# A change to a kernel

A Trainium2 kernel in raw Bass. Each change is traced through the code before it is run; then its result is given, and at the end why.

## The inputs

From the reference program:

~~~python
D_MODEL = 1024
BATCH = 1
SEQ = 512
DEPTH = 2
N_MIXERS = 2
N_HGRN_LAYERS = (DEPTH + 1) // 2
N_ATTN_LAYERS = DEPTH // 2
HGRN_EXPAND = 128
HGRN_HEADS = D_MODEL // HGRN_EXPAND
HGRN_KEY_DIM = HGRN_EXPAND
HGRN_VAL_DIM = D_MODEL // HGRN_HEADS
HGRN_QK_WIDTH = HGRN_HEADS * HGRN_KEY_DIM
HGRN_V_WIDTH = HGRN_HEADS * HGRN_VAL_DIM
HGRN_IN_WIDTH = 2 * HGRN_QK_WIDTH + 2 * HGRN_V_WIDTH
HGRN_CHUNK = 64
ATTN_HEAD_DIM = 128
DILATED_GROUPS = ((128, 1), (512, 4), (2048, 16))
HEADS_PER_GROUP = 4
N_GROUPS = len(DILATED_GROUPS)
ATTN_HEADS = HEADS_PER_GROUP * N_GROUPS
ATTN_WIDTH = ATTN_HEADS * ATTN_HEAD_DIM
ROPE_THETA = 10000.0
D_FF = ((8 * D_MODEL // 3 + 255) // 256) * 256
NORM_EPS = 1e-6
DEPTH_2 = 1
D_RNN = D_MODEL
RG_HEADS = 4
RG_BLOCK = D_RNN // RG_HEADS
RG_C = 8.0
CONV4_WIDTH = 4
D_CONV = D_MODEL
CONV3_WIDTH = 3
D_FF_2 = ((8 * D_MODEL + 3 * 256 - 1) // (3 * 256)) * 256
PLE_DIM = 256
EPS = 1e-6
W_IN = sum(IN_SPLITS)
_drawn_inputs = setup_inputs
def setup_inputs(seed=0):
    out = dict(first_inputs(seed))
    for name, value in second_inputs(seed + 1).items():
        if name != "x":
            out[name + "_2"] = value
    return out
def setup_inputs(seed=0):
    import zlib
    import numpy as np
    out = dict(_drawn_inputs(seed))
    spreads = {}
    factors = {'hgrn_out_norm': 3.08,
     'b_rg_r_2': 61.482,
     'b_rg_i_2': 32.893,
     'g_ple_2': 7.301,
     'norm_ffn': 3.586,
     'attn_w_qkv': 3.229,
     'attn_w_out': 3.226}
    for name, (base, spread) in spreads.items():
        noise = np.random.default_rng([zlib.crc32(name.encode()), seed]).standard_normal(out[name].shape)
        drawn = base * np.exp(spread * noise) if base else spread * noise
        out[name] = __import__('jax').numpy.asarray(drawn.astype(out[name].dtype))
    for name, factor in factors.items():
        out[name] = (out[name] * factor).astype(out[name].dtype)
    return out
~~~

## The kernel

This version passes the check below. Parts that the changes do not touch are left out, as marked.

~~~python
from contextlib import ExitStack
import itertools
import numpy as np
import concourse.bass as bass
from concourse import mybir
F32 = mybir.dt.float32
F32R = mybir.dt.float32r
U8 = mybir.dt.uint8
ALU = mybir.AluOpType
ACT = mybir.ActivationFunctionType
AX_X = mybir.AxisListType.X
P = 128
HP = P // 2
S = 512
DM = 1024
KC = DM // P
DFF = 2816
FT = DFF // P
TT = S // P
HG = 8
AH = 12
GH = 4
PLE = 256
PANEL = 2048
HALF = PANEL // KC
LEAST_BLOCK = 16
CUT = 32
LEVELS = (64, 32, 16, 8, 4, 2, 1)
EPS = 1e-6
ATT_SCALE = 128 ** -0.5
MASKED = -1e30
RG_C = 8.0
V_NORM = 0
V_LB = V_NORM + 9 * KC
V_HG = V_LB + 3 * KC
V_C4W = V_HG + 1
V_C4B = V_C4W + 4 * KC
V_BR = V_C4B + KC
V_BI = V_BR + KC
V_LAM = V_BI + KC
V_C3W = V_LAM + KC
V_ALL = V_C3W + 3 * KC
def panel_plan():
    at, first = 0, {}
    for name, n in (("f", 4), ("q", 4), ("i", 4), ("g", 4), ("hgrn_out", 4),
                    ("up0", FT), ("down0", 12),
                    ("a0", 6), ("a1", 4), ("a2", 4), ("v1", 2), ("v2", 2), ("attn_out", 8),
                    ("up1", FT), ("down1", 12),
                    ("rx", 4), ("cx", 8), ("rg", 2), ("bg", 8), ("yg", 8), ("rg_out", 4),
                    ("up2", FT), ("down2", 12), ("ple", 1), ("gate", 4)):
        first[name] = at
        at += n
    first["end"] = at
    return first
def group_plan():
    at, first = 0, {}
    for name, n in (("f", 4), ("q", 4), ("i", 4), ("g", 4), ("hgrn_out", 4),
                    ("up0", FT), ("down0", 4),
                    ("a0", 6), ("a1", 4), ("a2", 4), ("v1", 2), ("v2", 2), ("attn_out", 4),
                    ("up1", FT), ("down1", 4),
                    ("rx", 4), ("cx", 8), ("rg", 8), ("bg", 8), ("yg", 8), ("rg_out", 4),
                    ("up2", FT), ("down2", 4), ("ple", 4), ("gate", 4)):
        first[name] = at
        at += n
    return first
SQ0 = [KC * m for m in range(5)] + [KC * (m + 1) for m in range(5, 8)]
GAIN = [V_NORM + KC * m for m in range(5)] + [V_NORM + KC * (m + 1) for m in range(5, 8)]
TWIN = 4
HALVED = 4
WARM = 10
def splits_before(m):
    return m - 1 + (m > TWIN)
PAN = panel_plan()
GRP = group_plan()
PAIRS = HG // 2
STEPS = len(LEVELS) + 1
def mixer_order():
    f, q, i, g = PAN["f"], PAN["q"], PAN["i"], PAN["g"]
    order = [f, q, i, i + 1, i + 2, i + 3]
    for k in range(1, PAIRS):
        order += [f + k, q + k, g + k - 1]
    return order + [g + PAIRS - 1]
MIX = mixer_order()
HOUT = len(MIX)
LATE_HEADS = 5
TWO_LEVELS = 2
LEVEL_SLICES = ((0, 4, 3, 3, 3, 3, 3, 5), (0, 3, 3, 3, 3, 4, 3, 5), (0, 4, 3, 3, 3, 3, 2, 3), (0, 3, 2, 3, 2, 2, 2, 1))
HEAD_STEPS = {1: ((0, 0),), 2: ((0, 1),), 3: ((0, 2),), 4: ((0, 3), (1, 0)), 5: ((1, 1),), 6: ((1, 2),), 7: ((1, 3),)}
SLICES_BEFORE = [0] + list(itertools.accumulate(n for row in LEVEL_SLICES for n in row))
def at_f(p):
    return 6 + 3 * (p - 1) if p else 0
def at_q(p):
    return at_f(p) + 1
def at_g(p):
    return 8 + 3 * p if p < PAIRS - 1 else HOUT - 1
class Chain:
    def __init__(self, eng, sem):
        self.eng, self.sem, self.base, self.k, self.i, self.per = eng, sem, 0, 0, None, 0
    def now(self):
        return self.base + self.k if self.i is None else self.per * self.i + (self.base + self.k)
    def step(self, ins):
        ins.then_inc(self.sem, 1)
        self.k += 1
    def settle(self):
        self.eng.wait_ge(self.sem, self.now())
    def link(self, ins):
        self.step(ins)
        self.settle()
    def enter(self, i, per):
        self.base += self.k
        self.k, self.i, self.per = 0, i, per
    def leave(self, n):
        assert self.k == self.per, f"{self.k} steps in the body, {self.per} stated"
        self.base += self.per * n
        self.k, self.i = 0, None
FIRST_CUTS = (0, 1, 2, 4, 6, KC)
FIRST_PIECES = list(zip(FIRST_CUTS, FIRST_CUTS[1:]))
FAC_LO = 32
ROWS = 2 * CUT + GH
def row_of(hd):
    return CUT * (hd // GH) + hd % GH
def build(nc, wall, x_t, p_t, vecs_d, ident_d, cs_d, lmask_d, amask_d, sel_d, out_t):
    with ExitStack() as ctx:
        UNIT = 4 * S
        def sb(name, shape, dt=F32):
            return ctx.enter_context(nc.sbuf_tensor(name, shape, dt))
        def sem(name):
            return ctx.enter_context(nc.semaphore(name))
        h = sb("h", [P, KC, S])
        raw = sb("raw", [P, 2, PANEL])
        w_hi = sb("w_hi", [P, 2, PANEL], F32R)
        w_lo = sb("w_lo", [P, 2, PANEL], F32R)
        sq = sb("sq", [P, 2, S])
        region = {"un": (nc.sbuf_base + 31) // 32 * 32, "sq": (nc.sbuf_base + 31) // 32 * 32 - 2 * UNIT}
        un = sb("un", [P, 2, S])
        ssq = sb("ssq", [P, S])
        region["ssq2"] = (nc.sbuf_base + 31) // 32 * 32
        ssq2 = sb("ssq2", [P, S])
        rstd2 = sb("rstd2", [P, S])
        rstd = sb("rstd", [P, S])
        rcol = sb("rcol", [P, 2 * TT])
        ones_r = sb("ones_r", [P, P], F32R)
        ones = ones_r[:].bitcast(F32)
        ident = sb("ident", [P, P])
        vecs = sb("vecs", [P, V_ALL])
        eps = sb("eps", [P, 1])
        lb = sb("lb", [P, 6, KC])
        spl = sb("spl", [P, 6, KC])
        lmask = sb("lmask", [P, len(LEVELS) + 1, P], U8)
        amask = sb("amask", [P, 4, P])
        region["sel"] = (nc.sbuf_base + 31) // 32 * 32
        sel = sb("sel", [P, GH, P])
        cols = sb("cols", [P, 8, TT])
        k_endt, state = (t[:, 0:3 * P].rearrange("p (c d) -> p c d", d=P) for t in (ssq, ssq2))
        mst, lst = (t[:, 0:ROWS * TT].rearrange("p (g n) -> p g n", n=TT) for t in (ssq2, rstd2))
        sb("pad", [P, 16 + 2 * AH * TT])
        region["u"] = (nc.sbuf_base + 31) // 32 * 32
        sb("region_u", [P, 2 * KC * S])
        region["a"] = (nc.sbuf_base + 31) // 32 * 32
        sb("region_a", [P, 2 * FT * S])
        def place(name, where, unit, shape, dt=F32):
            return nc.alloc_sbuf_tensor_at(name, shape, dt, offset=region[where] + int(unit * UNIT))
        u_hi = place("u_hi", "u", 0, [P, KC, S], F32R)
        u_lo = place("u_lo", "u", KC, [P, KC, S], F32R)
        act_hi = place("act_hi", "a", 0, [P, FT, S], F32R)
        act_lo = place("act_lo", "a", FT, [P, FT, S], F32R)
        o_hi = place("o_hi", "a", 0, [P, HG, S], F32R)
        forget = place("forget", "a", 6, [P, 2 * S])
        o_lo = place("o_lo", "a", 8, [P, HG, S], F32R)
        query = place("query", "a", 14, [P, 2 * S])
        q_dec = [place(f"q_dec{e}", "a", 16 + 2 * e, [P, 2 * S]) for e in range(2)]
        key = [place(f"key{e}", "a", 20 + 2 * e, [P, 2 * S]) for e in range(2)]
        decay = [place(f"decay{e}", "a", 24 + 2 * e, [P, 2 * S]) for e in range(2)]
        val = place("val", "a", 28, [P, TT, DM])
        gate = place("gate", "a", 36, [P, 4, S])
        scores_of_pair = [place(f"score_pair{e}", "a", 40 + 2 * e, [P, 2 * S]) for e in range(2)]
        key_next = place("key_next", "a", 4, [P, 2 * S])
        q_next = place("q_next", "a", 12, [P, 2 * S])
        scores = [scores_of_pair[n // 2][:, (n % 2) * S:(n % 2 + 1) * S] for n in range(4)]
        lmask_f = place("lmask_f", "a", 41, [P, len(LEVELS) + 1, P])
        first_raw = [place(f"first_raw{p}", "a", 16 + 20 * p, [P, PANEL]) for p in range(2)]
        first_whi = [place(f"first_whi{p}", "a", 28 - 28 * p, [P, PANEL], F32R) for p in range(2)]
        first_wlo = [place(f"first_wlo{p}", "a", 32 - 24 * p, [P, PANEL], F32R) for p in range(2)]
        first_sq = place("first_sq", "a", 20, [P, KC, S])
        aqk = place("aqk", "a", 0, [P, 2 * AH, S])
        av = place("av", "a", 24, [P, 3, TT, S])
        o_raw = place("o_raw", "a", 0, [P, AH, S])
        ao_hi = place("ao_hi", "a", 12, [P, AH, S], F32R)
        ao_lo = place("ao_lo", "a", 24, [P, AH, S], F32R)
        cs = place("cs", "a", 36, [P, 2, S])
        rot = place("rot", "a", 38, [P, 2, S])
        s_ab = [place("s_a", "a", 40, [P, TT, P]), place("s_b", "a", 41, [P, TT, P])]
        av_moved = [place(f"av_moved{n}", *(("un", n - 2) if n // 2 else ("a", 42 + n)), [P, S]) for n in range(TT)]
        pt_a = place("pt_a", "a", 42, [P, TT, P])
        pt_b = place("pt_b", "a", 43, [P, TT, P])
        sel_r = place("sel_r", "sel", 0, [P, GH, P], F32R)
        erow = place("erow", "a", 12, [GH, 3, S])
        fac = place("fac", "a", 36, [P, 3, S], F32R)
        trow = place("trow", "a", 39, [GH, S])
        x4 = place("x4", "a", 0, [P, KC, S])
        x4_hi = place("x4_hi", "a", 8, [P, KC, S], F32R)
        x4_lo = place("x4_lo", "a", 16, [P, KC, S], F32R)
        rr = place("rr", "a", 24, [P, KC, S])
        cc = place("cc", "a", 32, [P, KC, S])
        m2 = place("m2", "a", 8, [P, KC, S])
        m_hi = place("m_hi", "a", 8, [P, KC, S], F32R)
        m_lo = place("m_lo", "a", 16, [P, KC, S], F32R)
        asq = place("asq", "a", 40, [P, 2, S])
        gel = place("gel", "a", 42, [P, 2, S])
        side = place("side", "a", 0, [P, KC, S])
        late_gate = place("late_gate", "a", 8, [P, S // 2])[:]
        sq8 = place("sq8", "a", 16, [P, KC, S])
        sum_hi = [place(f"sum_hi{a}", where, 0, [P, S], F32R) for a, where in enumerate(("sq", "un"))]
        sum_lo = [place(f"sum_lo{a}", where, 1, [P, S], F32R) for a, where in enumerate(("sq", "un"))]
        kept_hi = place("kept_hi", "a", 24, [P, 2, P], F32R)
        kept_lo = place("kept_lo", "a", 25, [P, 2, P], F32R)
        p_hi = place("p_hi", "ssq2", 0, [P, 2, S], F32R)
        p_lo = place("p_lo", "un", 0, [P, 2, S], F32R)
        PB = [ctx.enter_context(nc.psum_tensor(f"bank{i}", [P, S], F32)) for i in range(8)]
        MS = PB[4]
        def pair(g):
            return PB[2 * (g % 2)], PB[2 * (g % 2) + 1]
        def token_bank(n_th, t):
            return PB[6 + t] if n_th == 0 and t < 2 else PB[(2, 3, 6, 7)[t]] if n_th == 2 else PB[t]
        raw_loaded = [sem("raw_loaded0"), sem("raw_loaded1")]
        x_loaded = [sem(f"x_loaded{j}") for j in range(KC // 2)]
        vecs_loaded = sem("vecs_loaded")
        p_loaded = sem("p_loaded")
        const_loaded = sem("const_loaded")
        cs_loaded = sem("cs_loaded")
        out_stored = sem("out_stored")
        hi_ready = sem("hi_ready")
        lo_ready = sem("lo_ready")
        panel_done = sem("panel_done")
        group_free = sem("group_free")
        consts_ready = sem("consts_ready")
        waits_apart = sem("waits_apart")
        act_chain = sem("act_chain")
        dve_chain = sem("dve_chain")
        masks_ready = sem("masks_ready")
        h_ready = sem("h_ready")
        sq_ready = sem("sq_ready")
        sum_added = sem("sum_added")
        sum_turned = sem("sum_turned")
        sum_folded = sem("sum_folded")
        sum_upper = sem("sum_upper")
        sum_split = sem("sum_split")
        ms_ready = sem("ms_ready")
        columns_done = sem("columns_done")
        columns_scaled = sem("columns_scaled")
        rstd_ready = sem("rstd_ready")
        gains_joined = sem("gains_joined")
        first_loaded = [[sem(f"first_loaded{p}_{n}") for n in range(len(FIRST_PIECES))] for p in range(2)]
        x0_loaded = sem("x0_loaded")
        first_hi = sem("first_hi")
        first_lo = sem("first_lo")
        out_lo = sem("out_lo")
        osq_upper = sem("osq_upper")
        osq_split = sem("osq_split")
        o_made = sem("o_made")
        ohi_made = sem("ohi_made")
        uhi_ready = sem("uhi_ready")
        u_ready = sem("u_ready")
        sgin_ready = sem("sgin_ready")
        sg_ready = sem("sg_ready")
        r4_ready = sem("r4_ready")
        t5_ready = sem("t5_ready")
        r5_ready = sem("r5_ready")
        fin_ready = sem("fin_ready")
        qin_ready = sem("qin_ready")
        gin_ready = sem("gin_ready")
        query_ready = sem("query_ready")
        gate_ready = sem("gate_ready")
        forget_ready = sem("forget_ready")
        key_ready = sem("key_ready")
        tok_done = sem("tok_done")
        pin_ready = sem("pin_ready")
        bin_ready = sem("bin_ready")
        yin_ready = sem("yin_ready")
        act_ready = sem("act_ready")
        fsig_ready = sem("fsig_ready")
        lev_done = sem("lev_done")
        lev_free = sem("lev_free")
        first_dec = sem("first_dec")
        qdec_ready = sem("qdec_ready")
        qnext_ready = sem("qnext_ready")
# ... lines 287 to 360 left out
        def turn_of(m, a):
            return (un if m == TWIN and a == 0 else sq)[0:HP, 1, :]
        def wait_apart(eng, s, value):
            eng.wait_ge(s, value)
            eng.sem_inc(waits_apart, 1)
        def vec(first, j):
            return vecs[:, first + j:first + j + 1]
        def vec_i(first, i, step, s):
            return vecs[:, bass.ds(i * step + (first + s), 1)]
        def span_of(l):
            return 1 << (l - 1)
# ... lines 372 to 377 left out
        def halves_of(t, l):
            m = span_of(l)
            b = t.rearrange("p (n c) -> p n c", c=2 * m)
            return b[:, :, 0:m], b[:, :, m:2 * m]
        def later_half(t, l):
            m = span_of(l)
            return t.rearrange("p (a n c) -> p a n c", a=2 * TT, c=2 * m)[:, :, :, m:2 * m]
        def levels_at(p, l):
            if p >= TWO_LEVELS or l < 2 or p == 0 and l < 4:
                return (l,)
            return (l - 1, l) if l % 2 else ()
        def ahead(p, l):
            return l > 1 and l % 2 and l in levels_at(p, l) and len(levels_at(p, l)) == 2
        def next_at(p, l):
            return (STEPS // 2 - 1) * p + l // 2 - 1
        def quarters_of(t, l):
            b = t.rearrange("p (n c) -> p n c", c=4 * span_of(l))
            return [b[:, :, k * span_of(l):(k + 1) * span_of(l)] for k in range(4)]
        def level_mask(l):
            m = span_of(l)
            t = lmask[:, LEVELS.index(m), :].rearrange("p (a n c) -> p a n c", a=1, c=2 * m)[:, :, :, m:2 * m]
            return t.to_broadcast([P, 2 * TT, P // (2 * m), m])
        def beside_rows(m, b, odd):
            return slice(2 * m * b + m * odd, 2 * m * b + m * odd + m)
        def level_bank(l):
            return PB[5 + l % 2]
        def ends_of(p, l):
            t = decay_at(p, l).rearrange("p (n two) -> p n two", two=2)
            to = [P, S // span_of(l), span_of(l)]
            return t[:, :, 0:1].to_broadcast(to), t[:, :, 1:2].to_broadcast(to)
        def quarter_end(p, l, k):
            t = decay_at(p, l).rearrange("p (n four) -> p n four", four=4)
            return t[:, :, k:k + 1].to_broadcast([P, S // (2 * span_of(l)), span_of(l)])
        def late_head(p, l):
            if l == 5 and p:
                return 2 * p - 2
            if l == 1 and p > 1:
                return 2 * p - 3
        def tail_bank(hd):
            return PB[5] if hd == HG - 1 else PB[7]
        def root_bank(hd):
            return PB[6] if hd == HG - 1 else MS
        def key_bank(hd):
            return PB[hd - 1] if hd >= HG - 2 else tail_bank(hd)
        def root_of(hd):
            return rstd if hd == HG - 1 else rstd2
        def keys_turned(hd):
            t = decay[0][:, 0:3 * P].rearrange("p (c d) -> p c d", d=P)
            return t if hd == HG - 1 else k_endt
        def states_of(hd):
            t = decay[0][:, S:S + 3 * P].rearrange("p (c d) -> p c d", d=P)
            return t if hd == HG - 1 else state
        def score_bank(hd):
            return PB[5] if hd < GH else PB[5 + hd % 2]
        def turn_bank(hd):
            return PB[7] if hd < GH or hd % 2 == 0 else MS
        def weigh_bank(hd):
            return PB[7] if hd < GH else PB[(4, 5, 6, 7, 2, 3, 2, 3)[hd - GH]]
        def factor_bank(hd):
            return PB[(5, 6, 7, 4)[hd % 4]]
        def scores_of(hd):
            return s_ab[0 if hd < GH else hd % 2]
        def turned_scores(hd):
            return pt_a[:] if hd < GH else aqk[:, AH + hd, :].rearrange("p (n c) -> p n c", c=P)
        def row_bank(g):
            t = PB[5][CUT * g:CUT * g + GH, :]
            return by_residue(t, g) if g else in_order(t)
        def inverse_row():
            return PB[7][0:GH, :]
        def in_order(t, g=1):
            if g == 2:
                return t.rearrange("p (a b r) -> p a b r", b=TT, r=TT)
            return t.rearrange("p (a r) -> p a r", r=TT)
        def lrow(g):
            return ssq[0:GH, :] if g == 2 else sq[0:GH, g, :]
        def by_four(t):
            return t.rearrange("p (a r) -> p r a", r=TT)
        def by_residue(t, g=1):
            if g == 2:
                return t.rearrange("p (r b a) -> p a b r", r=TT, b=TT)
            return t.rearrange("p (r a) -> p a r", r=TT)
        def blocks_of(hd):
            at = hd // 2 % 2 * TT * CUT
            return s_ab[hd % 2][:].rearrange("p n c -> p (n c)")[:, at:at + TT * CUT]
        def by_tile(t):
            return t.rearrange("p (r a) -> p r a", r=TT)
        def qk_banks(g, t):
            return (PB[6], PB[7]) if (g, t) == (0, 2) else (PB[0], PB[1]) if (g, t) == (0, 3) else pair(GRP[f"a{g}"] + t)
        def rg_banks(q):
            return [PB[n] for n in ((4, 5), (6, 7), (0, 1), (2, 3))[q]]
        def side_weights(w):
            return w[:, PAN["ple"] % 2, :].rearrange("p (k c) -> p k c", c=DM)
        def tokens(t):
            return slice(t * S // 2, (t + 1) * S // 2)
        def part_bank(t, j):
            if t and j < 6:
                return PB[j + 1]
            return pair(GRP["gate"] + (2 if t else j // 2))[j % 2]
        def sum_bank(t):
            return PB[7] if t else MS
        def parts_before(t, j):
            return HALVED * t + j
        def ple_banks(q):
            return (PB[5], PB[6]) if q == 2 else pair(GRP["ple"] + q)
        def rx_banks(t):
            return [PB[n] for n in ((0, 1), (2, 3), (6, 7), (4, 5))[t]]
# ... lines 484 to 496 left out
            def first_weights(n):
                a, b = FIRST_PIECES[n]
                for p in range(2):
                    sp.dma_start(first_raw[p][:, a * HALF:b * HALF], wall[MIX[p]][:, a * HALF:b * HALF])\
                        .then_inc(first_loaded[p][n], 16)
# ... lines 502 to 549 left out
        def _(pool):
# ... lines 551 to 601 left out
            def head_lower(hd):
                pool.wait_ge(osq_upper, hd + 1)
                nc.gpsimd.tensor_tensor(sum_lo[1][:], sq[:, hd % 2, :], sum_hi[1][:].bitcast(F32), ALU.subtract)\
                    .then_inc(osq_split, 1)
# ... lines 606 to 620 left out
            for p in range(PAIRS):
                lo_piece(6 + 3 * p, 0, 4) if p == 0 else lo_piece(6 + 3 * p, 2, 4)
                if p < TWO_LEVELS:
                    fold_keys(p, 1)
                    lo_piece(7 + 3 * p, 0, 4)
# ... lines 626 to 677 left out
        def _(act):
            ch = Chain(act, act_chain)
            def af(out, in_, func, **k):
                return nc.scalar.activation(out, in_, func, **k)
# ... lines 682 to 701 left out
            def gain_of(m, j):
                return vec(GAIN[m] + (KC if m == TWIN else 0), j)
# ... lines 704 to 712 left out
            def turned_sums(m):
                for a in range(2 if m == TWIN else 1):
                    act.wait_ge(sum_added, SQ0[m] + (2 * KC - 1 + a if m == TWIN else KC))
                    af(turn_of(m, a), (ssq2 if a else ssq)[HP:P, :], ACT.Copy).then_inc(sum_turned, 1)
            def upper_sums(m):
                for a in range(2 if m == TWIN else 1):
                    act.wait_ge(sum_folded, splits_before(m) + a + 1)
                    af(sum_hi[a][0:HP, :], (ssq2 if a else ssq)[0:HP, :], ACT.Copy).then_inc(sum_upper, 1)
# ... lines 721 to 736 left out
            def column_scale():
                act.wait_ge(columns_done, 1)
                bank = PB[5][:, 0:2 * TT * CUT].rearrange("p (k c) -> p k c", c=CUT)
                af(rcol[:], bank[:, :, 0], ACT.Copy).then_inc(columns_scaled, 1)
                act.wait_ge(columns_scaled, 1)
# ... lines 742 to 772 left out
            def first_squares(j):
                af(first_sq[:, j, :], h[:, j, :], ACT.Square).then_inc(sq_ready, 1)
# ... lines 775 to 796 left out
            def sigmoids(p):
                act.wait_ge(fin_ready, p + 1)
                af(forget[:], forget[:], ACT.Sigmoid).then_inc(fsig_ready, 1)
            def queries(p):
                act.wait_ge(qin_ready, p + 1)
                af(query[:], query[:], ACT.Silu).then_inc(query_ready, 1)
            def gates(p):
                act.wait_ge(gin_ready, p + 1)
                t = gate[:, 2 * p % 4:2 * p % 4 + 2, :]
                af(t, t, ACT.Silu).then_inc(gate_ready, 1)
# ... lines 807 to 836 left out
            def root_log(hd):
                act.wait_ge(oms_done, hd + 1)
                if 0 < hd < HG - 1:
                    act.wait_ge(orstd_ready, hd)
                ch.step(af(root_of(hd)[:], root_bank(hd)[:], ACT.Ln, bias=eps[:, 0:1], scale=1.0 / P))
            def root_exp(hd):
                ch.settle()
                af(root_bank(hd)[:], root_of(hd)[:], ACT.Exp, scale=-0.5).then_inc(orstd_ready, 1)
            def tail(hd, step):
                if step == 0:
                    keys_by_token(hd)
                elif step == 2:
                    head_squares(hd)
            def head_upper(hd):
                act.wait_ge(o_made, hd - (HG - 2) + 1)
                af(o_hi[:, hd, :], root_bank(hd)[:], ACT.Copy).then_inc(ohi_made, 1)
            for p in range(PAIRS):
                if 0 < p < PAIRS - 1:
                    conv(7 + 3 * p)
                for l in range(1, STEPS):
# ... lines 857 to 871 left out
                    if p < PAIRS - 1 and l == 3:
                        conv(8 + 3 * p)
                    if p < PAIRS - 1 and l == (4 if p < TWO_LEVELS else 3):
                        sigmoids(p + 1)
                    if p < PAIRS - 1 and l == 5:
# ... lines 877 to 937 left out
            def attended(hd):
                act.wait_ge(pv_done, hd + 1)
                af(in_order(o_raw[:, hd, :], hd // GH), by_residue(weigh_bank(hd)[:], hd // GH), ACT.Copy)\
                    .then_inc(oraw_ready, 1)
            def weighted_upper(hd):
                act.wait_ge(prod_ready, hd + 1)
                af(ao_hi[:, hd, :], factor_bank(hd)[:], ACT.Copy).then_inc(aohi_ready, 1)
# ... lines 945 to 1050 left out
            def multipliers(a):
                act.wait_ge(m2_ready, 4 * a + 4)
                nc.scalar.preload_act_table(ACT.Sqrt)
                t = m2[:, 4 * a:4 * a + 4, :]
                af(t, t, ACT.Sqrt).then_inc(mult_ready, 1)
# ... lines 1056 to 1115 left out
            def part_gate(t, j):
                act.wait_ge(pin_ready, parts_before(t, j) + 1)
                b = part_bank(t, j)[:, tokens(t)]
                af(late_gate if (t, j) == (1, 7) else b, b, ACT.Tanh, scale=0.5).then_inc(sgate_ready, 1)
            def part_square(t, j):
                act.wait_ge(h_ready, KC * 7 + parts_before(t, j) + 1)
                af(sq8[:, j, tokens(t)], h[:, j, tokens(t)], ACT.Square).then_inc(sq_ready, 1)
            def last_log(t):
                act.wait_ge(ms_ready, 8 + t)
                ch.link(af(rstd[:, tokens(t)], sum_bank(t)[:, tokens(t)], ACT.Ln, bias=eps[:, 0:1], scale=1.0 / DM))
            def last_factor(t):
                af(sum_bank(t)[:, tokens(t)], rstd[:, tokens(t)], ACT.Exp, scale=-0.5).then_inc(rstd_ready, 1)
# ... lines 1128 to 1156 left out
        def _(dve):
# ... lines 1158 to 1160 left out
            def lower(m, j):
                dve.wait_ge(uhi_ready, KC * m + j + 1)
                stt(u_lo[:, j, :], h[:, j, :], vec(GAIN[m] + (KC if m == TWIN else 0), j), u_hi[:, j, :].bitcast(F32),
                    ALU.mult, ALU.subtract).then_inc(u_ready, 1)
# ... lines 1165 to 1195 left out
            def scaled_pair(g, tiles, ready, before):
                for c in range(2):
                    tt(tiles[c], pair(g)[c][:], rstd[:], ALU.mult).then_inc(ready, 1)
                dve.wait_ge(ready, before + 2)
                dve.sem_inc(group_free, 1)
# ... lines 1201 to 1222 left out
            def first_sums(j):
                total = PB[6][:]
                dve.wait_ge(sq_ready, j + 1)
                if j == 1:
                    tt(total, first_sq[:, 0, :], first_sq[:, 1, :], ALU.add).then_inc(sum_added, 2)
                elif j:
                    dve.wait_ge(sum_added, j)
                    tt(total if j < KC - 1 else ssq[:], total, first_sq[:, j, :], ALU.add).then_inc(sum_added, 1)
            lower(0, 0)
            lower(0, 1)
            row = [vecs[:, V_LB + KC * k:V_LB + KC * (k + 1)] for k in range(3)]
            lam = vecs[:, V_LAM:V_LAM + KC]
            ch.link(tt(lb[:, 3, :], row[0], row[1], ALU.max))
            ch.link(tt(lb[:, 3, :], lb[:, 3, :], row[2], ALU.max))
            for k in range(3):
                ins = tt(lb[:, k, :], row[k], lb[:, 3, :], ALU.subtract)
            ins.then_inc(lb_in, 1)
            ch.link(ts(spl[:, 2, :], lam, -1.0, None, ALU.mult))
            ch.link(ts(spl[:, 0, :], spl[:, 2, :], 0.0, None, ALU.max))
            tt(spl[:, 1, :], lam, spl[:, 2, :], ALU.min).then_inc(lb_in, 1)
            for j in range(KC):
                if j + 2 < KC:
                    lower(0, j + 2)
                first_sums(j)
            twin = vecs[:, GAIN[TWIN] + KC:GAIN[TWIN] + 2 * KC]
            tt(twin, vecs[:, GAIN[TWIN]:GAIN[TWIN] + KC], twin, ALU.mult).then_inc(gains_joined, 1)
            dve.wait_ge(lb_exp, 1)
            ch.link(tt(lb[:, 3, :], lb[:, 0, :], lb[:, 1, :], ALU.add))
            ch.link(tt(lb[:, 3, :], lb[:, 3, :], lb[:, 2, :], ALU.add))
            ch.link(nc.vector.reciprocal(lb[:, 4, :], lb[:, 3, :]))
            ch.link(tt(lb[:, 0, :], lb[:, 0, :], lb[:, 4, :], ALU.mult))
            ch.link(ts(lb[:, 1, :], lb[:, 0, :], -1.0, 1.0, ALU.mult, ALU.add))
            dve.wait_ge(rstd_ready, 1)
            def both_scaled(n, t, ready, before):
                for c in range(2):
                    ins = tt(t[:, c * S:(c + 1) * S], pair(n)[c][:], rstd[:], ALU.mult)
                ins.then_inc(ready, 1)
                dve.wait_ge(ready, before + 1)
                dve.sem_inc(group_free, 1)
            def forget_in(p):
                dve.wait_ge(panel_done, at_f(p) + 1)
                if p:
                    dve.wait_ge(kend_ready, (STEPS - 1) * (p - 1) + 1)
                    dve.wait_ge(decay_made, (STEPS - 1) * (p - 1) + 1)
                both_scaled(at_f(p), forget, fin_ready, p)
            def forgets(p):
                dve.wait_ge(fsig_ready, p + 1)
                for a in range(2):
                    t = forget[:, a * S:(a + 1) * S]
                    ins = ts(t, t, lb[:, 1, 2 * p + a:2 * p + a + 1], lb[:, 0, 2 * p + a:2 * p + a + 1], ALU.mult, ALU.add)
                ins.then_inc(forget_ready, 1)
            def keys(p):
                dve.wait_ge(forget_ready, p + 1)
                if p > 1:
                    dve.wait_ge(ket_done, 2 * p - 2)
                ts(key[p % 2][:], forget[:], -1.0, 1.0, ALU.mult, ALU.add).then_inc(key_ready, 1)
            def query_in(p):
                dve.wait_ge(panel_done, at_q(p) + 1)
                if p:
                    dve.wait_ge(lev_done, 2 * STEPS * (p - 1) + 2)
                both_scaled(at_q(p), query, qin_ready, p)
            def first_decay(p):
                dve.wait_ge(query_ready, p + 1)
                if p > 1:
                    dve.wait_ge(o_done, 2 * p - 2)
                tt(q_dec[p % 2][:], query[:], forget[:], ALU.mult).then_inc(first_dec, 1)
            def fold_queries(p, l):
                dve.wait_ge(lev_done, 2 * STEPS * p + 2 * l + 2)
                if l == 1:
                    dve.wait_ge(first_dec, p + 1)
                else:
                    dve.wait_ge(qdec_ready, (STEPS - 1) * p + l - 1)
                    dve.wait_ge(decay_made, (STEPS - 1) * p + l - 1)
                high = halves_of(q_dec[p % 2], l)[1]
                tt(high, high, ends_of(p, l)[0], ALU.mult).then_inc(qdec_ready, 1)
            def next_queries(p, l):
                dve.wait_ge(qdec_ready, (STEPS - 1) * p + l - 1)
                dve.wait_ge(decay_made, (STEPS - 1) * p + l - 1)
                to, t = quarters_of(q_next[:], l), quarters_of(q_dec[p % 2][:], l)
                cp(to[2], t[2]).then_inc(qnext_ready, 1)
                tt(to[3], t[3], quarter_end(p, l, 2), ALU.mult).then_inc(qnext_ready, 1)
            def next_keys(p, l):
                dve.wait_ge(kend_ready, (STEPS - 1) * p + l - 1)
                dve.wait_ge(decay_made, (STEPS - 1) * p + l - 1)
                to, t = quarters_of(key_next[:], l), quarters_of(key[p % 2][:], l)
                cp(to[1], t[1]).then_inc(knext_ready, 1)
                tt(to[0], t[0], quarter_end(p, l, 1), ALU.mult).then_inc(knext_ready, 1)
            def gate_in(p):
                n = at_g(p)
                dve.wait_ge(panel_done, n + 1)
                both_scaled(n, gate[:, 2 * p % 4:2 * p % 4 + 2, :].rearrange("p c s -> p (c s)"), gin_ready, p)
            def take_products(p):
                dve.wait_ge(lev_done, 2 * STEPS * p + 2)
                for b in range(P // CUT):
                    at = slice(CUT * b, CUT * (b + 1))
                    bank = PB[5][at, 0:2 * TT * CUT].rearrange("p (n c) -> p n c", c=CUT)
                    s3 = scores_of_pair[p % 2][at, :].rearrange("p (n c) -> p n c", c=P)[:, :, at]
                    own = lmask[at, len(LEVELS):len(LEVELS) + 1, at].to_broadcast([CUT, 2 * TT, CUT])
                    ins = nc.vector.copy_predicated(s3, own, bank)
                ins.then_inc(lev_free, 2)
            def take_level(p, l):
                n = 2 * STEPS * p + 2 * l
                dve.wait_ge(lev_done, n + 2)
                dve.wait_ge(lev_free, n)
                m = span_of(l)
                if m >= CUT:
                    to = scores_of_pair[p % 2][:].rearrange("p (n two c) -> p n two c", two=2, c=P)
                    for b in range(P // (2 * m)):
                        for odd in range(2):
                            taken = level_bank(l)[beside_rows(m, b, odd), 0:TT * m].rearrange("p (n c) -> p n c", c=m)
                            ins = cp(to[beside_rows(m, b, 0), :, odd, 2 * m * b + m:2 * m * (b + 1)], taken)
                    ins.then_inc(lev_free, 2)
                    return
                bank = level_bank(l)[:].rearrange("p (a n c) -> p a n c", a=2 * TT, c=span_of(l))
                nc.vector.copy_predicated(later_half(scores_of_pair[p % 2][:], l), level_mask(l), bank)\
                    .then_inc(lev_free, 2)
            def chunk_states(hd):
                bank, to = tail_bank(hd), states_of(hd)
                ends = decay_at(hd // 2, STEPS)[:, (hd % 2) * TT:(hd % 2 + 1) * TT]
                dve.wait_ge(kv_done, hd + 1)
                dve.wait_ge(decay_made, (STEPS - 1) * (hd // 2 + 1))
                if hd:
                    dve.wait_ge(o_done, hd if hd < HG - 1 else hd - 1)
                ch.link(cp(to[:, 0, :], bank[:, 0:P]))
                for c in range(1, 3):
                    ins = stt(to[:, c, :], to[:, c - 1, :], ends[:, c:c + 1], bank[:, c * P:(c + 1) * P],
                              ALU.mult, ALU.add)
                    if c == 1:
                        ch.link(ins)
                ins.then_inc(states_ready, 1)
            def head_taken(hd):
                dve.wait_ge(osq_ready, hd + 1)
                dve.wait_ge(gate_ready, hd // 2 + 1)
                t = gate[:, hd % 4, :]
                stt(t, tail_bank(hd)[:], vec(V_HG, 0), t, ALU.mult, ALU.mult).then_inc(on_ready, 1)
            def head_normed(hd):
                dve.wait_ge(on_ready, hd + 1)
                dve.wait_ge(orstd_ready, hd + 1)
                out = root_bank(hd)[:]
                ch.link(tt(out, out, gate[:, hd % 4, :], ALU.mult))
                ch.link(cp(o_hi[:, hd, :], out))
                tt(o_lo[:, hd, :], out, o_hi[:, hd, :].bitcast(F32), ALU.subtract).then_inc(oh_ready, 1)
            def last_squares_lower(hd):
                dve.wait_ge(osq_upper, hd + 1)
                tt(sum_lo[1][:], sq[:, hd % 2, :], sum_hi[1][:].bitcast(F32), ALU.subtract).then_inc(osq_split, 1)
            def last_made(hd):
                dve.wait_ge(on_ready, hd + 1)
                dve.wait_ge(orstd_ready, hd + 1)
                out = root_bank(hd)[:]
                tt(out, out, gate[:, hd % 4, :], ALU.mult).then_inc(o_made, 1)
            def last_lower(hd):
                dve.wait_ge(ohi_made, hd - (HG - 2) + 1)
                tt(o_lo[:, hd, :], root_bank(hd)[:], o_hi[:, hd, :].bitcast(F32), ALU.subtract).then_inc(oh_ready, 1)
            def tail(hd, step):
                if step == 1:
                    chunk_states(hd)
                elif step == 2:
                    head_taken(hd)
            forget_in(0)
            query_in(0)
            forgets(0)
            keys(0)
            first_decay(0)
            dve.wait_ge(lam_exp, 1)
            ch.link(ts(spl[:, 2, :], spl[:, 1, :], 2.0, None, ALU.add))
            ch.link(nc.vector.reciprocal(spl[:, 3, :], spl[:, 2, :]))
            ch.link(tt(spl[:, 1, :], spl[:, 1, :], spl[:, 3, :], ALU.mult))
            ch.link(tt(spl[:, 2, :], spl[:, 1, :], spl[:, 1, :], ALU.mult))
            ch.link(ts(spl[:, 3, :], spl[:, 2, :], 1.0 / 19, 1.0 / 17, ALU.mult, ALU.add))
            for k in (15, 13, 11, 9, 7, 5, 3, 1):
                ch.link(tt(spl[:, 3, :], spl[:, 3, :], spl[:, 2, :], ALU.mult))
                ch.link(ts(spl[:, 3, :], spl[:, 3, :], 1.0 / k, None, ALU.add))
            ch.link(tt(spl[:, 3, :], spl[:, 3, :], spl[:, 1, :], ALU.mult))
            ch.link(stt(spl[:, 0, :], spl[:, 3, :], 2.0, spl[:, 0, :], ALU.mult, ALU.add))
            ch.link(ts(spl[:, 0, :], spl[:, 0, :], RG_C, None, ALU.mult))
            ts(spl[:, 4, :], spl[:, 0, :], -1.0, None, ALU.mult)
            ts(spl[:, 5, :], spl[:, 0, :], -2.0, None, ALU.mult)
            dve.wait_ge(const_loaded, 80)
            cp(lmask[:], lmask_f[:]).then_inc(masks_ready, 1)
            dve.wait_ge(masks_ready, 1)
            for e in range(2):
                nc.vector.memset(scores_of_pair[e][:], 0.0)
            ch.step(nc.vector.memset(key_next[:], 0.0))
            cp(sel_r[:], sel[:]).then_inc(sel_ready, 1)
            ch.settle()
            def head_step(p, l):
                if p:
                    for e, step in HEAD_STEPS[l]:
                        tail(2 * p - 2 + e, step)
            for p in range(TWO_LEVELS):
                fold_queries(p, 1)
                if p:
                    next_queries(p, 2)
                take_products(p)
                take_level(p, 1)
                if p:
                    next_keys(p, 2)
                    head_step(p, 1)
                    gate_in(p - 1)
                    head_step(p, 2)
                else:
                    fold_queries(p, 2)
                    take_level(p, 2)
                for l in (3, 5):
                    if p or l == 5:
                        fold_queries(p, l - 1)
                    fold_queries(p, l)
                    head_step(p, l)
                    next_queries(p, l + 1)
                    if p or l == 5:
                        take_level(p, l - 1)
                    take_level(p, l)
                    next_keys(p, l + 1)
                    if l == 3:
                        forget_in(p + 1)
                        head_step(p, 4)
                        forgets(p + 1)
                    else:
                        keys(p + 1)
                query_in(p + 1)
                head_step(p, 6)
                take_level(p, 6)
                take_level(p, 7)
                first_decay(p + 1)
                head_step(p, 7)
                if p:
                    head_normed(2 * p - 2)
                fold_queries(p, 6)
                fold_queries(p, 7)
            for p in range(TWO_LEVELS, PAIRS):
                for l in range(1, STEPS):
                    last = p == PAIRS - 1 and l == STEPS - 1
                    if last:
                        take_level(p, l)
                    fold_queries(p, l)
                    if l == 1:
                        take_products(p)
                    elif p < PAIRS - 1 and l == 6:
                        query_in(p + 1)
                    elif p < PAIRS - 1 and l == 7:
                        first_decay(p + 1)
                    if not last:
                        take_level(p, l)
                    if p:
                        for e, step in HEAD_STEPS[l]:
                            tail(2 * p - 2 + e, step)
                        if l == (1 if p < PAIRS - 1 else 2):
                            gate_in(p - 1)
                        if p == PAIRS - 1 and l == 6:
                            gate_in(p)
                    if l == 2 and p > 1:
                        head_normed(2 * p - 3)
                    if p < PAIRS - 1:
                        if l == 3:
                            forget_in(p + 1)
                        elif l == 4:
                            forgets(p + 1)
                        elif l == 5:
                            keys(p + 1)
                    if l == 5 and p:
                        head_normed(2 * p - 2)
            chunk_states(HG - 2)
            chunk_states(HG - 1)
            head_normed(HG - 3)
            for hd in (HG - 2, HG - 1):
                head_taken(hd)
                last_squares_lower(hd)
            for hd in (HG - 2, HG - 1):
                last_made(hd)
                last_lower(hd)
            residual(PAN["hgrn_out"], GRP["hgrn_out"], 1, 0, 1)
            ffn(0, 1, 1)
            def rotate(g, t):
                for c in range(2):
                    j = (t // 2) * AH + GH * g + 2 * (t % 2) + c
                    dve.wait_ge(rot_ready, 2 * (4 * g + t) + c + 1)
                    bank = qk_banks(g, t)[c][:]
                    ch.step(tt(bank, bank, cs[:, 0, :], ALU.mult))
                    ch.link(tt(rot[:, c, :], rot[:, c, :], cs[:, 1, :], ALU.mult))
                    if g:
                        ins = tt(by_tile(aqk[:, j, :]), by_four(bank), by_four(rot[:, c, :]), ALU.add)
                    else:
                        ins = tt(aqk[:, j, :], bank, rot[:, c, :], ALU.add)
                ins.then_inc(qk_ready, 1)
                dve.wait_ge(qk_ready, 4 * g + t + 1)
                dve.sem_inc(group_free, 1)
            def spread(k, n=TT):
                return amask[:, k:k + 1, :].to_broadcast([P, n, P])
            def maxima(hd):
                r = 4 * (hd % 2)
                s_h = scores_of(hd)[:]
                dve.wait_ge(s_done, hd + 1)
                bank = score_bank(hd)[:].rearrange("p (n c) -> p n c", c=P)
                if hd >= 2 * GH:
                    ch.settle()
                    s_h = blocks_of(hd).rearrange("p (n c) -> p n c", c=CUT)
                    bank = score_bank(hd)[:, 0:TT * CUT].rearrange("p (n c) -> p n c", c=CUT)
                    mask = amask[:, 2:3, 0:CUT].to_broadcast([P, TT, CUT])
                else:
                    mask = spread(0)
                ch.step(tt(s_h, bank, mask, ALU.add))
                if hd < GH:
                    prev = PB[6][:, P:S].rearrange("p (n c) -> p n c", c=P)
                    ch.step(tt(s_ab[1][:, 1:TT, :], prev, spread(1, TT - 1), ALU.add))
                ch.settle()
                ch.step(nc.vector.tensor_reduce(mst[:, row_of(hd), :], s_h, AX_X, ALU.max))
                if hd < GH:
                    ch.link(nc.vector.tensor_reduce(cols[:, r + 3, 1:TT], s_ab[1][:, 1:TT, :], AX_X, ALU.max))
                    ch.step(tt(mst[:, row_of(hd), 1:TT], mst[:, row_of(hd), 1:TT], cols[:, r + 3, 1:TT], ALU.max))
                ch.settle()
                ts(cols[:, r + 1, :], mst[:, row_of(hd), :], -ATT_SCALE, None, ALU.mult).then_inc(max_ready, 1)
            def head_sums(hd):
                r = 4 * (hd % 2)
                dve.wait_ge(p_ready, hd + 1)
                if hd < GH:
                    ch.step(tt(lst[:, row_of(hd), 1:TT], lst[:, row_of(hd), 1:TT], cols[:, r + 3, 1:TT], ALU.add))
            def attended(hd):
                dve.wait_ge(pv_done, hd + 1)
                g = hd // GH
                if g == 0:
                    cp(o_raw[:, hd, :], weigh_bank(hd)[:]).then_inc(oraw_ready, 1)
                else:
                    cp(in_order(o_raw[:, hd, :], g), by_residue(weigh_bank(hd)[:], g)).then_inc(oraw_ready, 1)
            def cleared(hd):
                ch.step(nc.vector.memset(turned_scores(hd), 0.0))
            def turned(hd):
                dve.wait_ge(p_ready, hd + 1)
                ch.settle()
                for b in range(TT):
                    rows = slice(CUT * b, CUT * (b + 1))
                    ins = nc.vector.transpose(turned_scores(hd)[rows, :, rows], blocks_of(hd)[rows, :])
                ins.then_inc(blocks_turned, 1)
            dve.wait_ge(cs_loaded, 16)
            dve.wait_ge(rstd_ready, 3)
            for a in range(2):
                ins = tt(cs[:, a, :], cs[:, a, :], rstd[:], ALU.mult)
            ch.link(ins)
            for t in range(4):
                rotate(0, t)
            for g in (1, 2):
                for t in range(4):
                    hd = 4 * (g - 1) + t
                    if hd:
                        rotate(g, t)
                        head_sums(hd - 1)
                    maxima(hd)
                    if hd == 0:
                        rotate(g, t)
                    if 0 < hd <= GH:
                        attended(hd - 1)
            nc.vector.memset(fac[:].bitcast(F32), 0.0).then_inc(fac_zeroed, 1)
            head_sums(7)
            for b in range(TT):
                rows = slice(CUT * b, CUT * (b + 1))
                ins = cp(amask[rows, 2, 0:CUT], amask[rows, 0, rows])
            ch.step(ins)
            maxima(8)
            maxima(9)
            cleared(8)
            cleared(9)
            for hd in (8, 9):
                head_sums(hd)
                turned(hd)
            maxima(10)
            maxima(11)
            cleared(10)
            cleared(11)
            dve.wait_ge(mrows_done, 1)
            ch.link(cp(trow[:], PB[5][0:GH, :]))
            for g in (1, 2):
                ch.link(tt(in_order(trow[:], g), in_order(trow[:], g), row_bank(g), ALU.max))
            for g in range(3):
                ins = tt(in_order(erow[:, g, :], g), row_bank(g), in_order(trow[:], g), ALU.subtract)
            ins.then_inc(row_diff, 1)
            head_sums(10)
            head_sums(11)
            ch.settle()
            dve.sem_inc(sums_ready, 1)
            turned(10)
            turned(11)
            dve.wait_ge(row_exp, 1)
            dve.wait_ge(lrows_done, 1)
            for g in range(3):
                tt(in_order(lrow(g), g), row_bank(g), in_order(erow[:, g, :], g), ALU.mult).then_inc(lrow_ready, 1)
            dve.wait_ge(lrow_ready, 3)
            ch.link(tt(trow[:], lrow(0), lrow(1), ALU.add))
            tt(trow[:], trow[:], lrow(2), ALU.add).then_inc(sums_joined, 1)
            dve.wait_ge(join_inverse, 1)
            for g in range(3):
                tt(erow[:, g, :], erow[:, g, :], inverse_row(), ALU.mult).then_inc(fac_made, 1)
            for g in range(3):
                dve.wait_ge(fac_upper, g + 1)
                tt(fac[FAC_LO:FAC_LO + GH, g, :], erow[:, g, :], fac[0:GH, g, :].bitcast(F32), ALU.subtract)\
                    .then_inc(fac_ready, 1)
            for hd in (6, 7):
                attended(hd)
            def weighted(hd):
                dve.wait_ge(fac_done, hd + 1)
                dve.wait_ge(oraw_ready, hd + 1)
                bank = factor_bank(hd)[:]
                tt(bank, o_raw[:, hd, :], bank, ALU.mult).then_inc(prod_ready, 1)
# ... lines 1624 to 1639 left out
            def rx_scale(t):
                dve.wait_ge(panel_done, PAN["rx"] + t + 1)
                for c in range(2):
                    b = rx_banks(t)[c][:]
                    tt(b, b, rstd[:], ALU.mult).then_inc(rx_scaled, 1)
# ... lines 1645 to 1662 left out
            def x4_lower(t):
                for j in (2 * t, 2 * t + 1):
                    dve.wait_ge(x4_upper, j + 1)
                    tt(x4_lo[:, j, :], x4[:, j, :], x4_hi[:, j, :].bitcast(F32), ALU.subtract).then_inc(x4_ready, 1)
# ... lines 1667 to 1690 left out
            def scan(k):
                if k % 4 == 0:
                    dve.wait_ge(mult_ready, k // 4 + 1)
                ch.link(tt(x4[:, k, :], x4[:, k, :], m2[:, k, :], ALU.mult))
                ch.step(nc.vector.tensor_tensor_scan(rr[:, k, :], rr[:, k, :], x4[:, k, :], 0.0, ALU.mult, ALU.add))
# ... lines 1696 to 1727 left out
            def gated(b, j, n, cut):
                dve.wait_ge(sgate_ready, n + 1)
                ch.link(stt(b[:, cut], b[:, cut], 1.0, side[:, j, cut], ALU.add, ALU.mult))
                stt(h[:, j, cut], b[:, cut], 0.5, h[:, j, cut], ALU.mult, ALU.add).then_inc(h_ready, 1)
# ... lines 1732 to 1753 left out
            def part_scaled(t, j):
                dve.wait_ge(last_part, parts_before(t, j) - HALVED + 1)
                b = part_bank(t, j)[:, tokens(t)]
                tt(b, b, rstd[:, tokens(t)], ALU.mult).then_inc(pin_ready, 1)
            def part_gated(t, j):
                gated(part_bank(t, j), j, parts_before(t, j), tokens(t))
            def part_sums(t, j):
                last_sums(j, parts_before(t, j), tokens(t))
# ... lines 1762 to 1767 left out
            def last_square():
                dve.wait_ge(h_ready, KC * 7 + parts_before(1, 7) + 1)
                x = h[:, 7, tokens(1)]
                tt(sq8[:, 7, tokens(1)], x, x, ALU.mult).then_inc(sq_ready, 1)
# ... lines 1772 to 1805 left out
        def _(pe):
            def mm(out, lhsT, rhs, start=True, stop=True):
                return nc.tensor.matmul(out, lhsT, rhs, start=start, stop=stop, skip_group_check=True)
            def at(c, i, step):
                return c if i is None else i * step + c
# ... lines 1811 to 1938 left out
                def part(t, j, k, v, x, first, last):
                    c, s = j % 2, (PAN["gate"] + j // 2) % 2
                    w = v[:, s, :].rearrange("p (k c) -> p k c", c=HALF)
                    return mm(part_bank(t, j)[:, tokens(t)], w[:, k, c * P:(c + 1) * P], x[:, k, tokens(t)], first, last)
# ... lines 1943 to 1977 left out
            def near(t, n):
                return t[:, n * P:(n + 1) * P]
            def far(t, n):
                return t[:, n::TT]
            def ffn(f, m):
                project(f"up{f}", FT, u_hi, u_lo, m)
                residual(f"down{f}", act_hi, act_lo, (0, 8, 16, FT), (act_ready, FT * f))
# ... lines 1985 to 2003 left out
            def out_step(n, k):
                pe.wait_ge(oh_ready, k + 1)
                pe.wait_ge(out_lo, 4 * (n - HOUT) + k // 2 + 1)
                k_step(n, k, o_hi, o_lo)
            def early_late(bank, k, q, m, b, col):
                early, late = slice(2 * m * b, 2 * m * b + m), slice(2 * m * b + m, 2 * m * (b + 1))
                return mm(bank[early, col + m * b:col + m * (b + 1)], k[:, early], q[:, late])
# ... lines 2011 to 2016 left out
            def level(p, l, a):
                later = ahead(p, l)
                q = query if l == 0 else q_next if later else q_dec[p % 2]
                k = key_next if later else key[p % 2]
                if a == 0 and p < TWO_LEVELS and l > (1 if p else 3):
                    pe.wait_ge(qnext_ready, 2 * next_at(p, l))
                    pe.wait_ge(knext_ready, 2 * next_at(p, l))
# ... lines 2024 to 2179 left out
            def rows(src, done):
                for n in range(TT):
                    ins = nc.tensor.transpose(near(PB[5][0:ROWS, :], n), src[:, :, n], ident[:])
                ins.then_inc(done, 1)
# ... lines 2184 to 2203 left out
            def beside_a2(n):
                if n == 1:
                    weigh(3)
# ... lines 2207 to 2315 left out
def _tiles(v):
    return np.asarray(v).reshape(-1, P).T
def _panel(w, ks, cols):
    t = np.asarray(w).reshape(-1, P, w.shape[-1])[list(ks)][:, :, cols]
    t = t.transpose(1, 0, 2).reshape(P, -1)
    return np.pad(t, ((0, 0), (0, PANEL - t.shape[1])))
def _panels(i):
    def cols(*starts):
        return np.concatenate([np.arange(c, c + P) for c in starts])
    def whole(w, first, n):
        return [_panel(w, range(KC), cols(first + 256 * k, first + 256 * k + P)) for k in range(n)]
    def paired(w, a, b, n):
        return [_panel(w, range(KC), cols(a + P * k, b + P * k)) for k in range(n)]
    def by_tokens(w, first, n):
        return [_panel(w, range(4 * s, 4 * s + 4), np.arange(first + S * k, first + S * (k + 1)))
                for k in range(n) for s in range(2)]
    def cut(w, cuts):
        return [_panel(w, range(a, b), cols(256 * k, 256 * k + P))
                for k in range(4) for a, b in zip(cuts, cuts[1:])]
    def ffn(w_in, w_down):
        return paired(w_in, 0, DFF, FT), cut(w_down, (0, 8, 16, FT))
# ... lines 2337 to 2374 left out
def kernel(**inputs):
# ... lines 2376 to 2385 left out
    args = [nc.dram_tensor(k, a.shape, mybir.dt.from_np(a.dtype), kind="ExternalInput").ap()
            for k, a in arrays.items()]
    out = nc.dram_tensor("out_t", (DM, S), F32, kind="ExternalOutput").ap()
# ... lines 2389 to 2392 left out
~~~

## The check

Each version is built for the chip and then run in the instruction-level simulator with its race detector on. The run must end, and the outputs must be finite and agree with the reference within bounds. A version can fail by a data race, a semaphore race, a deadlock, NaN or inf, wrong values, a read of memory that it has not written, or a refusal by the build. The simulator fills memory that was never written with NaN and refuses most reads of bytes that still belong to an earlier tile.

## Change 1, to the kernel above

~~~diff
--- before.py
+++ after.py
@@ -83,7 +83,7 @@
 MIX = mixer_order()
 HOUT = len(MIX)
 LATE_HEADS = 5
-TWO_LEVELS = 2
+TWO_LEVELS = 3
 LEVEL_SLICES = ((0, 4, 3, 3, 3, 3, 3, 5), (0, 3, 3, 3, 3, 4, 3, 5), (0, 4, 3, 3, 3, 3, 2, 3), (0, 3, 2, 3, 2, 2, 2, 1))
 HEAD_STEPS = {1: ((0, 0),), 2: ((0, 1),), 3: ((0, 2),), 4: ((0, 3), (1, 0)), 5: ((1, 1),), 6: ((1, 2),), 7: ((1, 3),)}
 SLICES_BEFORE = [0] + list(itertools.accumulate(n for row in LEVEL_SLICES for n in row))
~~~

### Trace

1. The diff has one hunk: `TWO_LEVELS` goes from 2 to 3. It touches `levels_at`, `ahead`, `next_at`, the Pool branch `if p < TWO_LEVELS`, the ScalarE level at which `sigmoids(p + 1)` is issued, the two DVE loops over `p`, the PE waits on `qnext_ready` and `knext_ready`, and the semaphores `on_ready`, `orstd_ready` and `oh_ready` through `head_normed`.

2. Constants: `PAIRS = 4`, `STEPS = 8`, `HG = 8`. The first DVE loop now runs p = 0, 1, 2. The second, `range(TWO_LEVELS, PAIRS)`, runs p = 3 only. Pair 2 moves from the second body to the first.

3. Calls to `head_normed` in the passing version. First loop: `if p: head_normed(2 * p - 2)` gives head 0 at p = 1. Second loop, p = 2: `if l == 2 and p > 1: head_normed(2 * p - 3)` gives head 1, and `if l == 5 and p: head_normed(2 * p - 2)` gives head 2. At p = 3 it gives heads 3 and 4. After the loops `head_normed(HG - 3)` gives head 5, and `last_lower` covers heads 6 and 7. That makes eight increments of `oh_ready`, one per head.

4. The same calls after the change. First loop: p = 1 gives head 0, p = 2 gives head 2. The first body has no call with `2 * p - 3`. Second loop, p = 3: heads 3 and 4. Then head 5, and `last_lower` for 6 and 7. Head 1 is never normed. `o_hi[:, 1, :]` and `o_lo[:, 1, :]` get no write from these lines, and `oh_ready` is incremented seven times in the printed code.

5. Who waits on that count? `out_step(n, k)` has `pe.wait_ge(oh_ready, k + 1)` and then `k_step(n, k, o_hi, o_lo)`. `o_hi` is `[P, HG, S]`, so `k` indexes eight heads. With k = 7 the wait needs 8 and the semaphore stops at 7. The loop calling `out_step` is left out, but the passing count of eight matches HG. TensorE stops at that wait, and no printed line can release it.

6. Does an earlier `out_step` read unwritten bytes first? With k = 1 the wait needs 2, which is now met by head 2's increment. TensorE would read `o_hi[:, 1, :]` (unit 1 of region a) and `o_lo[:, 1, :]` (unit 9). Those units lie under `first_whi[1]` (offset `28 - 28 * 1 = 0`, 2048 floats = 4 units) and `first_wlo[1]` (offset 8). So the bytes belong to earlier tiles, and a refused read is possible there if the run gets that far. With k = 2 the wait for 3 is met by head 3, after head 2, so that read stays ordered.

7. Does the run get that far? `HOUT` places the output panels after all mixer panels, so the p = 2 work comes first. Follow DVE at p = 2. `fold_queries(2, 1)` waits `lev_done >= 2*8*2 + 4 = 36`. `next_queries(2, 2)` follows, and `next_at(2, 3) = 3*2 + 0 = 6`. PE waits `qnext_ready >= 12` or so at l = 2 (`next_at(2, 2) = 6`). The increments so far: p = 0 makes two calls (l + 1 = 4, 6), 4 increments. p = 1 makes three calls, total 10. `next_queries(2, 2)` brings 12. At l = 3, `next_at = 6` needs 12, which is met. At p = 0, l = 4 gives `next_at = 1`, needing 2, which is consistent. These counts scale with p.

8. Buffers for the look-ahead. `q_next` sits at unit 12, size 2 units, over `o_lo[:, 4:6]`. `key_next` sits at unit 4, over `o_hi[:, 4:6]`. Heads 4 and 5 are normed at p = 3, l = 5 and after, later than pair 2's look-ahead in DVE program order. No new overlap in time shows in these lines.

9. The norm chain. `root_bank(hd)` is `MS` for heads below 7. `head_normed(2)` at the end of p = 2 waits `orstd_ready >= 3`. `late_head(p, l)` returns head 1 at p = 2, l = 1 and head 2 at p = 2, l = 5. ScalarE writes the root of head 1 into `MS`, and PE later writes head 2's sums into `MS`. If that PE write waits on `oh_ready >= 2` to free `MS`, it needs an increment that only `head_normed(2)` can give, and that call needs `orstd_ready >= 3`, which closes a cycle already at p = 2. The PE and ScalarE lines for this are left out, so this earlier stall is not claimed.

10. Other moved calls. `gate_in(1)` stays at p = 2 near l = 1. `forget_in(3)`, `forgets(3)`, `keys(3)`, `query_in(3)` and `first_decay(3)` are all still issued in the first body, and `sigmoids(3)` moves to l = 4 with them. The PE order against `LEVEL_SLICES` row 2, unchanged for the one-level schedule, is left out. `gate_in(2)` at p = 3, l = 2 overwrites `gate[:, 0:2]`, where head 1's product was left unread. No space or operand changes.

11. Weighing. The missing `head_normed(1)` is certain: `oh_ready` ends one short on every schedule, and every wait on it shifts by one head. A read of stale bytes in `o_hi[:, 1, :]` is possible before the last wait, and a race or semaphore race from the new schedule is possible too. A stall on `oh_ready`, either in the norm chain of pair 2 or at the final `out_step`, is the fault that the count forces. The forecast is a deadlock.

Verdict before the run: it deadlocks (chance of passing: 2 in 100).

### Result

The version deadlocked.

~~~text
DeadlockException: Deadlock detected!
simulate(): machine quiescent with 8 timeline(s) still parked — deadlock:
  Core 0: PE waits for DVE, DVE waits for PE.
  The program has branches, so an instruction said to be still to come may never run.
  Core 0: PE is stuck at I-5850 (EventSemaphore, just before kernel.py:1808): oh_ready (Sem187) is 1 and must be >= 2. DVE I-2640 (TensorTensor, kernel.py:1364) would add 1, but comes 19 instructions after I-2613, where DVE is stuck; 5 more instructions would add to it.
  Core 0: DVE is stuck at I-2613 (EventSemaphore, just before kernel.py:1258): panel_done (Sem113) is 13 and must be >= 14. PE I-5870 (Matmult, kernel.py:1808) would add 1, but comes 20 instructions after I-5850, where PE is stuck; 79 more instructions would add to it.
  Core 0: ACT is stuck at I-840 (EventSemaphore, just before kernel.py:681): oms_done (Sem184) is 2 and must be >= 3. PE I-5852 (Matmult, kernel.py:1808) would add 1, but comes 2 instructions after I-5850, where PE is stuck; 5 more instructions would add to it.
  Core 0: SP is stuck at I-11058 (FusedRegOps, just before kernel.py:492): lo_ready (Sem112) is 15 and must be >= 16. PL I-567 (TensorTensor, kernel.py:572) would add 1, but comes 8 instructions after I-554, where PL is stuck; 7 more instructions would add to it.
  Core 0: PL is stuck at I-554 (TensorTensor, kernel.py:572): hi_ready (Sem111) is 15 and must be >= 16. ACT I-846 (Activation, kernel.py:681) would add 1, but comes 6 instructions after I-840, where A
~~~

## Trying a fix

Steps 4 and 9 found it: pair 2 never calls `head_normed(1)`. PE's line has `oh_ready` at 1, needing 2; the named DVE increment lies past DVE's own wait, `panel_done` 13 of 14 (`query_in(3)`). Head 1 must be normed before that wait.

~~~diff
--- before.py
+++ after.py
@@ -1421,4 +1421,6 @@
                     gate_in(p - 1)
                     head_step(p, 2)
+                    if p > 1:
+                        head_normed(2 * p - 3)
                 else:
                     fold_queries(p, 2)
~~~

At p = 2 head 1 is normed after `head_step(p, 2)`, as in the second loop at l = 2, so `oh_ready` reaches 2 before `query_in(3)` and eight in all. Pair 1 is untouched by `p > 1`. The new risk is DVE's earlier wait on `orstd_ready`, whose ScalarE and TensorE order is partly left out, or a race in pair 2's two-level schedule that the stall hid. Matching slice totals at l = 3 and l = 5 favour a pass. Chance of passing: 75 in 100.

The patched version passed the check.

The run confirms that the head 1 norm was missing and shows no race or wrong value behind it; the patched version was not run on a chip. The patch cures the fault and keeps pair 2 in the first loop. "Matching slice totals at l = 3" is false: through l = 3, `LEVEL_SLICES` row 2 sums to 10 and row 1 to 9; both reach 16 at l = 5. The forecast's view of the `orstd_ready` wait rested on left-out lines.

## Why change 1 failed

The rule comes from the code: `oh_ready` must rise once per head, in head order. Before the change, pair 2 ran in the second DVE loop, where `if l == 2 and p > 1: head_normed(2 * p - 3)` normed head 1; the first loop had no such call. A chip would hang too (not run): the Trainium skill, "Debugging Trainium Hangs", names unsatisfiable semaphore waits as a cause of hangs.

The trace in hindsight. Steps 3 and 4 decided it. Step 5 is false in "TensorE stops at that wait": PE stopped at `oh_ready >= 2` with value 1, not at 8 with 7. Step 11 is false in "every wait on it shifts by one head": a wait for 1 is still met by head 0. It is also false in "`oh_ready` ends one short on every schedule": in the run it stood at 1 of eight, because the stall kept the later increments from being made. Step 9 guessed the left-out PE wait, and the message bears it out, though DVE parks earlier, in `query_in(3)`, not on `orstd_ready >= 3`. Steps 5, 9 and 10 rested on left-out lines. "No space or operand changes" in step 10 holds only for the calls listed there: in `level`, `ahead` now makes pair 2 read `q_next` and `key_next`. The stale read of step 6 was not reached, since head 2's increment, which step 6 has meeting the wait for 2, never came; the patched version writes head 1.

To carry over. When a constant moves an index from one loop body to another, list the calls each body makes for that index and count the increments of each semaphore again. Then look for the first wait that the missing increment starves, not only the last.
